# A change to a kernel

A Trainium2 kernel in Tile for eight cores. Each change is traced through the code before it is run; then its result is given, and at the end why.

## The inputs

From the reference program:

~~~python
D_MODEL = 1024
BATCH = 1
SEQ = 1024
DEPTH = 1
MIX_WIDTH = D_MODEL
ATTN_WIDTH = MIX_WIDTH // 2
POOL_WIDTH = MIX_WIDTH - ATTN_WIDTH
HEAD_DIM = 64
N_HEADS = ATTN_WIDTH // HEAD_DIM
POOL_WINDOWS = (2, 4, 8, 16)
N_POOL_GROUPS = len(POOL_WINDOWS)
POOL_GROUP = POOL_WIDTH // N_POOL_GROUPS
D_FF = 4 * D_MODEL
PLE_DIM = 256
Q_BLOCK = 128
LN_EPS = 1e-5
RMS_EPS = 1e-6
DN_ALPHA = float((2 * DEPTH) ** 0.25)
DN_BETA = float((8 * DEPTH) ** -0.25)
PROJ_WIDTH = 3 * ATTN_WIDTH + POOL_WIDTH
kernel_name = "hymba_stickbreak_pool_deepnorm"
_first_inputs = setup_float32
_narrow_inputs = setup_float32
~~~

The reference program's inputs, by name, type and shape, before any split over the cores:

~~~text
x: bfloat16 [1, 1024, 1024]
p: bfloat16 [1, 1, 1024, 256]
emb_ln_g: bfloat16 [1024]
emb_ln_b: bfloat16 [1024]
w_in: bfloat16 [1, 1024, 2048]
attn_out_g: bfloat16 [1, 512]
w_pool: bfloat16 [1, 4, 128, 128]
pool_scale: bfloat16 [1, 512]
w_out: bfloat16 [1, 1024, 1024]
ln1_g: bfloat16 [1, 1024]
ln1_b: bfloat16 [1, 1024]
w_up: bfloat16 [1, 1024, 4096]
w_down: bfloat16 [1, 4096, 1024]
ln2_g: bfloat16 [1, 1024]
ln2_b: bfloat16 [1, 1024]
w_ple: bfloat16 [1, 256, 1024]
w_ple_gate: bfloat16 [1, 1024, 1024]
ln3_g: bfloat16 [1, 1024]
ln3_b: bfloat16 [1, 1024]
~~~

## The kernel

This version passes the check below.

~~~python
import concourse.bass as bass
from concourse import mybir
BF = mybir.dt.bfloat16
F32 = mybir.dt.float32
AF = mybir.ActivationFunctionType
OP = mybir.AluOpType
ALPHA = float(2 ** 0.25)
LN_EPS = 1e-5
RMS_EPS = 1e-6
CORES = [list(range(8))]
ROW = ("core_a", "core_b", "hbm")
def input_shard_spec():
    return {"p": (None, None, ROW, None)}
def kernel(tc, ins, outs):
    nc = tc.nc
    out = outs[0]
    pid = nc.partition_id()
    x = ins["x"][0]
    w_in = ins["w_in"][0]
    w_out = ins["w_out"][0]
    w_up = ins["w_up"][0]
    w_down = ins["w_down"][0]
    w_gate = ins["w_ple_gate"][0]
    w_ple = ins["w_ple"][0]
    cp = tc.alloc_tile_pool(name="const", bufs=1)
    wp = tc.alloc_tile_pool(name="weights", bufs=1)
    sp = tc.alloc_tile_pool(name="work", bufs=1)
    ap = tc.alloc_tile_pool(name="attn", bufs=1)
    pp = tc.alloc_tile_pool(name="psum", bufs=1, space=bass.MemoryType.PSUM)
    def big():
        return pp.tile([128, 1024], F32, name="big", tag="big", bufs=2)
    def tps():
        return pp.tile([128, 8, 128], BF, name="tps", tag="tps", bufs=2)
    def small():
        return pp.tile([128, 512], F32, name="sm", tag="sm", bufs=2)
    ident = cp.tile([128, 128], BF, name="ident")
    nc.gpsimd.memset(ident[:], 0.0)
    nc.gpsimd.affine_select(out=ident[:], in_=ident[:], pattern=[[-1, 128]], compare_op=OP.not_equal,
                            fill=1.0, base=0, channel_multiplier=1)
    mask = cp.tile([128, 128], BF, name="mask")
    nc.gpsimd.memset(mask[:], 0.0)
    nc.gpsimd.affine_select(out=mask[:], in_=mask[:], pattern=[[-1, 128]], compare_op=OP.is_gt,
                            fill=-1e30, base=0, channel_multiplier=1)
    neghalf = cp.tile([128, 8], F32, name="neghalf")
    nc.gpsimd.memset(neghalf[:], -0.5)
    def rsqrt(dst, var, eps):
        nc.gpsimd.tensor_scalar(out=dst, in0=var, scalar1=eps, scalar2=None, op0=OP.add)
        nc.gpsimd.tensor_tensor(out=dst, in0=dst, in1=neghalf[:, 0:dst.shape[1]], op=OP.pow)
    xin = [ap.tile([128, 1024], BF, name="xin", bufs=8) for _ in range(8)]
    xr = x.rearrange("(t p) d -> p t d", p=128)
    wq = ap.tile([128, 8, 4, 64], BF, name="wq")
    w_in_r = w_in.rearrange("(k p) (s h c) -> p k s h c", p=128, s=4, h=8)
    VEC = [("emb_ln_g", 8), ("emb_ln_b", 8), ("ln1_g", 8), ("ln1_b", 8), ("ln2_g", 8), ("ln2_b", 8),
           ("attn_out_g", 4), ("pool_scale", 4)]
    vrows = [ap.tile([16, 128], BF, name="vrows0"), ap.tile([40, 128], BF, name="vrows1")]
    def vload(eng, i):
        name, n = VEC[i]
        r0 = sum(m for _, m in VEC[(0 if i < 2 else 2):i])
        src = ins[name][:] if name.startswith("emb") else ins[name][0]
        eng.dma_start(out=vrows[i >= 2][r0:r0 + n, :], in_=src.rearrange("(k p) -> k p", p=128))
    nc.sync.dma_start(out=xin[0][:], in_=xr[:, 0])
    vload(nc.scalar, 0)
    vload(nc.scalar, 1)
    for sec in range(4):
        nc.sync.dma_start(out=wq[:, :, sec, :],
                          in_=w_in_r[:, :, sec, bass.ds(pid, 1), :].rearrange("p k h c -> p k (h c)"))
    for t in range(1, 8):
        nc.sync.dma_start(out=xin[t][:], in_=xr[:, t])
    for i in range(2, 8):
        vload(nc.sync, i)
    xown = sp.tile([128, 1024], BF, name="xown")
    nc.sync.dma_start(out=xown[:], in_=x[bass.ds(pid * 128, 128), :])
    wpl = cp.tile([64, 8, 128], BF, name="wpl")
    nc.sync.dma_start(out=wpl[:], in_=ins["w_pool"][0].rearrange("g (h c) d -> c (g h) d", h=2))
    pown = sp.tile([128, 256], BF, name="pown")
    nc.sync.dma_start(out=pown[:], in_=ins["p"][0, 0])
    wo = wp.tile([128, 8, 1024], BF, name="wo", tag="wo")
    wu = wp.tile([128, 8, 4096], BF, name="wu", tag="wu")
    wl = wp.tile([128, 2, 1024], BF, name="wl")
    chain = []
    def wload(dst, src):
        i = nc.sync.dma_start(out=dst, in_=src)
        if len(chain) >= 2:
            tc.add_manual_dep(i.ins, chain[-2].ins.name,
                              mybir.DependencyInfo(mybir.DependencyClass.Sync, mybir.DependencyReason.DATA),
                              reason="limit weight loads in flight")
        chain.append(i)
    w_out_r = w_out.rearrange("(k p) n -> p k n", p=128)
    for k in (4, 6, 0, 2):
        wload(wo[:, k:k + 2], w_out_r[:, k:k + 2])
    w_up_r = w_up.rearrange("(k p) n -> p k n", p=128)
    for j in range(16):
        wload(wu[:, :, j * 256:(j + 1) * 256], w_up_r[:, :, j * 256:(j + 1) * 256])
    wload(wl[:], w_ple.rearrange("(k p) n -> p k n", p=128))
    BC = ["emb_ln_g", "emb_ln_b", "ln1_g", "ln1_b", "ln2_g", "ln2_b", "ln3_g", "ln3_b"]
    bc = {}
    for name in BC:
        src = ins[name][:] if name.startswith("emb") else ins[name][0]
        bc[name] = (ap if name.startswith("emb") else cp).tile([128, 1024], BF, name="bc_" + name)
        wload(bc[name][:], src.partition_broadcast(128))
    col = {}
    def vectors(part, names):
        m = sum(n for _, n in names)
        vps = tps()
        nc.tensor.transpose(vps[:, 0, 0:m], vrows[part][:], ident[0:m, 0:m])
        vf = cp.tile([128, m], F32, name="vT%d" % part)
        nc.vector.tensor_copy(out=vf[:], in_=vps[:, 0, 0:m])
        o = 0
        for name, n in names:
            col[name] = vf[:, o:o + n]
            o += n
        return vps, vf
    vps, _ = vectors(0, VEC[:2])
    vb = ap.tile([128, 16], BF, name="vb")
    nc.scalar.copy(out=vb[:], in_=vps[:, 0, 0:16])
    gb = ap.tile([128, 2, 8, 128], BF, name="gb", tag="E", bufs=2)
    nc.vector.tensor_copy(out=gb[:].rearrange("p v k m -> p (v k) m"),
                          in_=vb[:].unsqueeze(2).to_broadcast([128, 16, 128]))
    fold = small()
    for v in range(2):
        for k in range(8):
            nc.tensor.matmul(fold[:, v * 256:(v + 1) * 256], lhsT=gb[:, v, k],
                             rhs=wq[:, k].rearrange("p s c -> p (s c)"), start=(k == 0), stop=(k == 7))
    foldm = ap.tile([128, 256], BF, name="foldm")
    nc.scalar.activation(foldm[:], fold[:, 0:256], AF.Copy, scale=1.0 / 1024)
    foldb = ap.tile([128, 256], F32, name="foldb")
    nc.scalar.copy(out=foldb[:], in_=fold[:, 256:512])
    wqc = ap.tile([128, 8, 256], BF, name="wqc")
    for k in range(8):
        nc.vector.tensor_scalar(out=wqc[:, k], in0=wq[:, k].rearrange("p s c -> p (s c)"),
                                scalar1=col["emb_ln_g"][:, k:k + 1], scalar2=None, op0=OP.mult)
    nc.vector.tensor_tensor(out=wqc[:], in0=wqc[:], in1=foldm[:].unsqueeze(1).to_broadcast([128, 8, 256]),
                            op=OP.subtract)
    ball = ap.tile([128, 4, 3, 128], BF, name="ball", tag="w", bufs=2)
    band = ap.tile([128, 3, 128], BF, name="band")
    def build_bands():
        cnt = ap.tile([128, 128], F32, name="cnt", tag="b", bufs=2)
        nc.gpsimd.iota(cnt[:], pattern=[[1, 128]], base=1, channel_multiplier=0, allow_small_or_imprecise_dtypes=True)
        bandf = ap.tile([128, 128], F32, name="bandf", tag="b", bufs=2)
        for g, w in enumerate((2, 4, 8, 16)):
            nc.gpsimd.memset(ball[:, g, 0:2], 1.0 / w)
            nc.vector.tensor_scalar(out=bandf[:], in0=cnt[:], scalar1=float(w), scalar2=None, op0=OP.min)
            nc.vector.reciprocal(out=bandf[:], in_=bandf[:])
            nc.vector.tensor_copy(out=ball[:, g, 2], in_=bandf[:])
            for m in (0, 2):
                nc.gpsimd.affine_select(out=ball[:, g, m], in_=ball[:, g, m], pattern=[[1, 128]],
                                        compare_op=OP.is_ge, fill=0.0, base=0, channel_multiplier=-1)
                nc.gpsimd.affine_select(out=ball[:, g, m], in_=ball[:, g, m], pattern=[[-1, 128]],
                                        compare_op=OP.is_ge, fill=0.0, base=w - 1, channel_multiplier=1)
            nc.gpsimd.affine_select(out=ball[:, g, 1], in_=ball[:, g, 1], pattern=[[-1, 128]], compare_op=OP.is_ge,
                                    fill=0.0, base=w - 1 - 128, channel_multiplier=1)
        nc.gpsimd.tensor_copy(out=band[:], in_=ball[:, bass.ds(pid // 2, 1)].rearrange("p o m t -> p (o m) t"))
        for m in (0, 2):
            nc.vector.tensor_tensor(out=band[:, m], in0=band[:, m], in1=ident[:], op=OP.subtract)
    qkT = ap.tile([128, 1024], BF, name="qkT")
    kT0 = ap.tile([128, 1024], BF, name="kT0")
    nc.gpsimd.memset(kT0[64:128, :].bitcast(F32), 0.0)
    qkvu = ap.tile([128, 8, 256], BF, name="qkvu")
    send_d = ap.tile([64, 8, 128], BF, name="send_d")
    send_o = ap.tile([128, 8, 64], BF, name="send_o")
    xTs, rstds, ws = {}, {}, {}
    def load_norm(t):
        tp = tps()
        for k in range(8):
            nc.tensor.transpose(tp[:, k], xin[t][:, k * 128:(k + 1) * 128], ident[:])
        xTs[t] = ap.tile([128, 8, 128], BF, name="xTa", bufs=2)
        nc.scalar.copy(out=xTs[t][:], in_=tp[:])
        st = ap.tile([128, 2, 6], F32, name="sta", bufs=3)
        for h in range(2):
            nc.vector.bn_stats(out=st[:, h], in_=xin[t][:, h * 512:(h + 1) * 512])
        mv = ap.tile([128, 2], F32, name="mva", bufs=3)
        nc.vector.bn_aggr(out=mv[:], in_=st[:])
        rstds[t] = ap.tile([128, 1], F32, name="rstda", bufs=4)
        rsqrt(rstds[t][:], mv[:, 1:2], LN_EPS)
    def project(t):
        pq = small()
        for k in range(8):
            nc.tensor.matmul(pq[:, 0:256], lhsT=xTs[t][:, k], rhs=wqc[:, k], start=(k == 0), stop=(k == 7))
        nc.vector.scalar_tensor_tensor(out=qkvu[:, t], in0=pq[:, 0:256], scalar=rstds[t][:], in1=foldb[:],
                                       op0=OP.mult, op1=OP.add)
        tq = tps()
        nc.tensor.transpose(tq[:, 0], qkvu[:, t, 0:128], ident[:])
        nc.tensor.transpose(tq[:, 1], qkvu[:, t, 64:192], ident[:])
        cs = slice(t * 128, (t + 1) * 128)
        nc.vector.tensor_copy(out=qkT[:, cs], in_=tq[:, 0])
        nc.vector.tensor_copy(out=kT0[0:64, cs], in_=tq[0:64, 1])
    def pooldiff(t):
        pd = small()
        nc.tensor.matmul(pd[0:64, 0:128], lhsT=qkvu[:, t, 192:256], rhs=band[:, 2 if t == 0 else 0],
                         start=True, stop=(t == 0))
        if t > 0:
            nc.tensor.matmul(pd[0:64, 0:128], lhsT=qkvu[:, t - 1, 192:256], rhs=band[:, 1], start=False, stop=True)
        nc.scalar.copy(out=send_d[:, t], in_=pd[0:64, 0:128])
    def scores(t):
        N = 128 * (t + 1)
        z = big()
        for c0 in range(0, N, 512):
            c1 = min(N, c0 + 512)
            nc.tensor.matmul(z[:, c0:c1], lhsT=qkT[:, t * 128:(t + 1) * 128], rhs=kT0[:, c0:c1], start=True,
                             stop=(c1 != N))
        nc.tensor.matmul(z[:, N - 128:N], lhsT=ident[:], rhs=mask[:], start=False, stop=True)
        b = ap.tile([128, 1024], F32, name="b", bufs=2)
        E = ap.tile([128, 1025], F32, name="E", tag="E", bufs=2)
        w = ap.tile([128, 1024], BF, name="w", tag="w", bufs=2)
        nc.gpsimd.memset(E[:, N:N + 1], 1.0)
        parts = [(0, N)] if N <= 512 else [(N // 256 * 128, N), (0, N // 256 * 128)]
        for lo, hi in parts:
            nc.scalar.activation(b[:, lo:hi], z[:, lo:hi], AF.Sigmoid, scale=-0.125)
        for lo, hi in parts:
            rb = b[:, lo:hi][:, ::-1]
            nc.vector.tensor_tensor_scan(E[:, lo:hi][:, ::-1], rb, rb, 1.0 if hi == N else E[:, hi:hi + 1],
                                         OP.mult, OP.bypass)
            nc.gpsimd.tensor_tensor(out=w[:, lo:hi], in0=E[:, lo + 1:hi + 1], in1=E[:, lo:hi], op=OP.subtract)
        ws[t] = w
    def attend(t):
        w = ws[t]
        tw = tps()
        for kb in reversed(range(t + 1)):
            nc.tensor.transpose(tw[:, kb], w[:, kb * 128:(kb + 1) * 128], ident[:])
        wT = ap.tile([128, 8, 128], BF, name="wT", bufs=2)
        nc.scalar.copy(out=wT[:, 0:t + 1], in_=tw[:, 0:t + 1])
        po = small()
        for kb in range(t + 1):
            nc.tensor.matmul(po[:, 0:64], lhsT=wT[:, kb], rhs=qkvu[:, kb, 128:192], start=(kb == 0), stop=(kb == t))
        sq = ap.tile([128, 64], BF, name="sq", bufs=2)
        ss = ap.tile([128, 1], F32, name="ss", bufs=2)
        nc.scalar.activation(sq[:], po[:, 0:64], AF.Square, scale=0.125, accum_out=ss[:])
        rr = ap.tile([128, 1], F32, name="rr", bufs=2)
        rsqrt(rr[:], ss[:], RMS_EPS)
        return nc.vector.tensor_scalar(out=send_o[:, t], in0=po[:, 0:64], scalar1=rr[:], scalar2=None, op0=OP.mult)
    rcv_d = sp.tile([64, 8, 128], BF, name="rcv_d")
    rcv_o = sp.tile([128, 8, 64], BF, name="rcv_o")
    ET = mybir.EngineType
    with tc.manual_schedule(engines={ET.PE, ET.Activation, ET.DVE, ET.Pool}):
        load_norm(0)
        load_norm(1)
        build_bands()
        project(0)
        load_norm(2)
        project(1)
        pooldiff(0)
        order = [1, 2, 3, 4, 7, 6, 5, 0]
        ready = 1
        for n, t in enumerate(order):
            while ready < min(7, t + 1):
                ready += 1
                if ready + 1 < 8:
                    load_norm(ready + 1)
                if ready == t:
                    pass
                project(ready)
                pooldiff(ready - 1)
                if ready == 7:
                    pooldiff(7)
            scores(t)
            if n > 0:
                attend(order[n - 1])
        vectors(1, VEC[2:])
        last_o = attend(order[-1])
    with tc.collective(replica_groups=CORES, shared_outs=[rcv_d[:]], sems=1) as cc:
        (r,) = cc.sems
        n = cc.remote_dma_broadcast_einops(rcv_d[:], send_d[:], remote_sem=r, rearrange="R p S f -> S p R f")
        cc.wait_inc(r, n, acquire=[rcv_d[:]])
    with tc.collective(replica_groups=CORES, shared_outs=[rcv_o[:]], sems=1) as cc:
        (r,) = cc.sems
        n = cc.remote_dma_broadcast_einops(rcv_o[:], send_o[:], remote_sem=r, rearrange="R p S f -> S p R f")
        cc.wait_inc(r, n, acquire=[rcv_o[:]])
    def stats(src):
        st = sp.tile([128, 2, 6], F32, name="st", bufs=2)
        for h in range(2):
            nc.vector.bn_stats(out=st[:, h], in_=src[:, h * 512:(h + 1) * 512])
        mv = sp.tile([128, 2], F32, name="mv", bufs=2)
        nc.vector.bn_aggr(out=mv[:], in_=st[:])
        rstd = sp.tile([128, 1], F32, name="rstd", bufs=2)
        rsqrt(rstd[:], mv[:, 1:2], LN_EPS)
        return mv, rstd
    def norm(dst, src, mv, rstd):
        nc.vector.tensor_scalar(out=dst, in0=src, scalar1=mv[:, 0:1], scalar2=rstd[:], op0=OP.subtract, op1=OP.mult)
    def affine(dst, nrm, g, b):
        nc.gpsimd.tensor_tensor(out=dst, in0=nrm, in1=bc[g][:], op=OP.mult)
        nc.gpsimd.tensor_tensor(out=dst, in0=dst, in1=bc[b][:], op=OP.add)
    mv, rstd = stats(xown)
    nx = sp.tile([128, 1024], BF, name="nx")
    norm(nx[:], xown[:], mv, rstd)
    res = sp.tile([128, 1024], F32, name="res")
    affine(res[:], nx[:], "emb_ln_g", "emb_ln_b")
    ap.release()
    dp = tc.alloc_tile_pool(name="wdown", bufs=1, reuse_waits="tile")
    wd = dp.tile([128, 32, 1024], BF, name="wd")
    wg = wp.tile([128, 8, 1024], BF, name="wg", tag="wo")
    w_down_r = w_down.rearrange("(k p) n -> p k n", p=128)
    for j in range(16):
        wload(wd[:, 2 * j:2 * j + 2], w_down_r[:, 2 * j:2 * j + 2])
    w_gate_r = w_gate.rearrange("(k p) n -> p k n", p=128)
    for k in range(0, 8, 2):
        wload(wg[:, k:k + 2], w_gate_r[:, k:k + 2])
    yT = sp.tile([128, 4, 128], BF, name="yT")
    py = small()
    for g in range(4):
        for h in range(2):
            nc.tensor.matmul(py[:, g * 128:(g + 1) * 128], lhsT=wpl[:, 2 * g + h], rhs=rcv_d[:, 2 * g + h],
                             start=(h == 0), stop=(h == 1))
    for g in range(4):
        nc.vector.tensor_scalar(out=yT[:, g], in0=py[:, g * 128:(g + 1) * 128],
                                scalar1=col["pool_scale"][:, g:g + 1], scalar2=None, op0=OP.mult)
    pm = big()
    for h in range(2):
        for g in range(4):
            nc.tensor.matmul(pm[:, h * 512:(h + 1) * 512], lhsT=yT[:, g], rhs=wo[:, 4 + g, h * 512:(h + 1) * 512],
                             start=(g == 0), stop=False)
    tpp = tps()
    for k in range(2):
        nc.tensor.transpose(tpp[:, k], pown[:, k * 128:(k + 1) * 128], ident[:])
    pT = sp.tile([128, 2, 128], BF, name="pT")
    nc.vector.tensor_copy(out=pT[:], in_=tpp[:, 0:2])
    pl = big()
    for h in range(2):
        for k in range(2):
            nc.tensor.matmul(pl[:, h * 512:(h + 1) * 512], lhsT=pT[:, k], rhs=wl[:, k, h * 512:(h + 1) * 512],
                             start=(k == 0), stop=(k == 1))
    ple = sp.tile([128, 1024], BF, name="ple")
    nc.scalar.copy(out=ple[:], in_=pl[:])
    to = tps()
    rof = rcv_o[:].rearrange("p r f -> p (r f)")
    for k in range(4):
        nc.tensor.transpose(to[:, k], rof[:, k * 128:(k + 1) * 128], ident[:])
    oT = sp.tile([128, 4, 128], BF, name="oT")
    for k in range(4):
        nc.vector.tensor_scalar(out=oT[:, k], in0=to[:, k], scalar1=col["attn_out_g"][:, k:k + 1],
                                scalar2=None, op0=OP.mult)
    for h in range(2):
        for k in range(4):
            nc.tensor.matmul(pm[:, h * 512:(h + 1) * 512], lhsT=oT[:, k], rhs=wo[:, k, h * 512:(h + 1) * 512],
                             start=False, stop=(k == 3))
    def add_ln(ps, g, b):
        r = sp.tile([128, 1024], F32, name="r")
        for h in range(2):
            hs = slice(h * 512, (h + 1) * 512)
            nc.vector.scalar_tensor_tensor(out=r[:, hs], in0=res[:, hs], scalar=ALPHA, in1=ps[:, hs],
                                           op0=OP.mult, op1=OP.add)
        mv, rstd = stats(r)
        nrm = sp.tile([128, 1024], BF, name="nrm")
        for h in range(2):
            hs = slice(h * 512, (h + 1) * 512)
            norm(nrm[:, hs], r[:, hs], mv, rstd)
        tn = tps()
        xT = sp.tile([128, 8, 128], BF, name="xT")
        for k in range(8):
            nc.tensor.transpose(tn[:, k], nrm[:, k * 128:(k + 1) * 128], ident[:])
        for k in range(8):
            if k % 2:
                nc.scalar.activation(xT[:, k], tn[:, k], AF.Identity, bias=col[b][:, k:k + 1],
                                     scale=col[g][:, k:k + 1])
            else:
                nc.vector.tensor_scalar(out=xT[:, k], in0=tn[:, k], scalar1=col[g][:, k:k + 1],
                                        scalar2=col[b][:, k:k + 1], op0=OP.mult, op1=OP.add)
        affine(res[:], nrm[:], g, b)
        return xT
    x1T = add_ln(pm, "ln1_g", "ln1_b")
    hT = sp.tile([128, 32, 128], BF, name="hT")
    for j in range(4):
        ph = big()
        for f in range(8):
            ff = j * 8 + f
            for k in range(8):
                nc.tensor.matmul(ph[:, f * 128:(f + 1) * 128], lhsT=wu[:, k, ff * 128:(ff + 1) * 128], rhs=x1T[:, k],
                                 start=(k == 0), stop=(k == 7))
        for h in range(2):
            rl = sp.tile([128, 512], BF, name="rl", bufs=2)
            nc.scalar.activation(rl[:], ph[:, h * 512:(h + 1) * 512], AF.Relu)
            dst = hT[:, j * 8 + h * 4:j * 8 + h * 4 + 4].rearrange("p a b -> p (a b)")
            nc.vector.tensor_tensor(out=dst, in0=rl[:], in1=rl[:], op=OP.mult)
    pdn = big()
    for k in range(32):
        for h in range(2):
            nc.tensor.matmul(pdn[:, h * 512:(h + 1) * 512], lhsT=hT[:, k], rhs=wd[:, k, h * 512:(h + 1) * 512],
                             start=(k == 0), stop=(k == 31))
    x2T = add_ln(pdn, "ln2_g", "ln2_b")
    pg = big()
    r3 = sp.tile([128, 1024], F32, name="r")
    for h in range(2):
        hs = slice(h * 512, (h + 1) * 512)
        for k in range(8):
            nc.tensor.matmul(pg[:, hs], lhsT=x2T[:, k], rhs=wg[:, k, hs], start=(k == 0), stop=(k == 7))
        sg = sp.tile([128, 512], BF, name="sg", tag="rl", bufs=2)
        nc.scalar.activation(sg[:], pg[:, hs], AF.Sigmoid)
        sgm = sp.tile([128, 512], BF, name="sgm", bufs=2)
        nc.vector.tensor_tensor(out=sgm[:], in0=sg[:], in1=ple[:, hs], op=OP.mult)
        nc.vector.scalar_tensor_tensor(out=r3[:, hs], in0=res[:, hs], scalar=ALPHA, in1=sgm[:],
                                       op0=OP.mult, op1=OP.add)
    mv, rstd = stats(r3)
    n3 = sp.tile([128, 1024], BF, name="nrm")
    norm(n3[:], r3[:], mv, rstd)
    y = sp.tile([128, 1024], BF, name="nx")
    nc.vector.tensor_tensor(out=y[:], in0=n3[:], in1=bc["ln3_g"][:], op=OP.mult)
    nc.vector.tensor_tensor(out=y[:], in0=y[:], in1=bc["ln3_b"][:], op=OP.add)
    every = wp.tile([128, 8, 1024], BF, name="every", tag="wu")
    with tc.collective(replica_groups=CORES, shared_outs=[every[:]], sems=1) as cc:
        (r,) = cc.sems
        n = cc.remote_dma_broadcast_einops(every[:], y[:], remote_sem=r, repeat="R p f -> S p R f")
        cc.wait_inc(r, n, acquire=[every[:]])
    nc.sync.dma_start(out=out[0].rearrange("(r p) f -> p r f", p=128), in_=every[:])
    for pool in (pp, dp, sp, wp, cp):
        pool.release()
~~~

## The check

Each version is built for the chip and then run in the instruction-level simulator with its race detector on. The run must end, and the outputs must be finite and agree with the reference within bounds. A version can fail by a data race, a semaphore race, a deadlock, NaN or inf, wrong values, a read of memory that it has not written, or a refusal by the build. The simulator fills memory that was never written with NaN and refuses most reads of bytes that still belong to an earlier tile. Tile gives a tile its slot at its first write; tiles of one tag take their slots in the order in which the code first writes them, while other ready work may be reordered; a deadlock over slots is found when the kernel is built. The race detector takes semaphore waits and drains, with what follows from them, as order. Queue order serves between TensorE's matmuls and transposes, except in the row-tile case below; on another engine it does not order a compute instruction's write after an earlier compute instruction's read, whatever the distance. It also counts as data races, when nothing orders them, two engines on one PSUM bank and 32-partition quadrant, reads included; two matmuls from different row tiles of one tiling mode into one bank and quadrant; and two Pool instructions in which different Q7 cores both read or both write the same 16 partitions, the cores being counted from each operand's start partition. A wait on an engine's compute instruction covers its earlier compute instructions. Most reads of SBUF or PSUM bytes last written under another tensor's name are refused, padding included.

## Change 1, to the kernel above

~~~diff
--- before.py
+++ after.py
@@ -33,22 +33,22 @@
         return pp.tile([128, 8, 128], BF, name="tps", tag="tps", bufs=2)
     def small():
         return pp.tile([128, 512], F32, name="sm", tag="sm", bufs=2)
+    warm = cp.tile([128, 512], BF, name="warm")
+    nc.vector.memset(warm[:], 0.0)
+    dum = cp.tile([128, 1], F32, name="dum")
+    nc.scalar.activation(dum[:], warm[:, 0:1], AF.Sigmoid)
     ident = cp.tile([128, 128], BF, name="ident")
     nc.gpsimd.memset(ident[:], 0.0)
     nc.gpsimd.affine_select(out=ident[:], in_=ident[:], pattern=[[-1, 128]], compare_op=OP.not_equal,
                             fill=1.0, base=0, channel_multiplier=1)
-    mask = cp.tile([128, 128], BF, name="mask")
-    nc.gpsimd.memset(mask[:], 0.0)
-    nc.gpsimd.affine_select(out=mask[:], in_=mask[:], pattern=[[-1, 128]], compare_op=OP.is_gt,
-                            fill=-1e30, base=0, channel_multiplier=1)
     neghalf = cp.tile([128, 8], F32, name="neghalf")
     nc.gpsimd.memset(neghalf[:], -0.5)
     def rsqrt(dst, var, eps):
         nc.gpsimd.tensor_scalar(out=dst, in0=var, scalar1=eps, scalar2=None, op0=OP.add)
-        nc.gpsimd.tensor_tensor(out=dst, in0=dst, in1=neghalf[:, 0:dst.shape[1]], op=OP.pow)
+        return nc.gpsimd.tensor_tensor(out=dst, in0=dst, in1=neghalf[:, 0:dst.shape[1]], op=OP.pow)
     xin = [ap.tile([128, 1024], BF, name="xin", bufs=8) for _ in range(8)]
     xr = x.rearrange("(t p) d -> p t d", p=128)
-    wq = ap.tile([128, 8, 4, 64], BF, name="wq")
+    wq = ap.tile([128, 8, 4, 64], BF, name="wq", tag="b", bufs=3)
     w_in_r = w_in.rearrange("(k p) (s h c) -> p k s h c", p=128, s=4, h=8)
     VEC = [("emb_ln_g", 8), ("emb_ln_b", 8), ("ln1_g", 8), ("ln1_b", 8), ("ln2_g", 8), ("ln2_b", 8),
            ("attn_out_g", 4), ("pool_scale", 4)]
@@ -58,18 +58,43 @@
         r0 = sum(m for _, m in VEC[(0 if i < 2 else 2):i])
         src = ins[name][:] if name.startswith("emb") else ins[name][0]
         eng.dma_start(out=vrows[i >= 2][r0:r0 + n, :], in_=src.rearrange("(k p) -> k p", p=128))
-    nc.sync.dma_start(out=xin[0][:], in_=xr[:, 0])
+    def wqload(eng, sec):
+        eng.dma_start(out=wq[:, :, sec, :],
+                      in_=w_in_r[:, :, sec, bass.ds(pid, 1), :].rearrange("p k h c -> p k (h c)"))
+    xown = sp.tile([128, 1024], BF, name="xown")
+    nc.sync.dma_start(out=xown[:], in_=x[bass.ds(pid * 128, 128), :])
     vload(nc.scalar, 0)
     vload(nc.scalar, 1)
-    for sec in range(4):
-        nc.sync.dma_start(out=wq[:, :, sec, :],
-                          in_=w_in_r[:, :, sec, bass.ds(pid, 1), :].rearrange("p k h c -> p k (h c)"))
-    for t in range(1, 8):
+    wqload(nc.sync, 0)
+    wqload(nc.scalar, 2)
+    wqload(nc.sync, 1)
+    wqload(nc.scalar, 3)
+    for t in range(4):
         nc.sync.dma_start(out=xin[t][:], in_=xr[:, t])
+    def stats(src):
+        st = sp.tile([128, 2, 6], F32, name="st", bufs=2)
+        for h in range(2):
+            nc.vector.bn_stats(out=st[:, h], in_=src[:, h * 512:(h + 1) * 512])
+        mv = sp.tile([128, 2], F32, name="mv", bufs=2)
+        nc.vector.bn_aggr(out=mv[:], in_=st[:])
+        rstd = sp.tile([128, 1], F32, name="rstd", bufs=2)
+        i = rsqrt(rstd[:], mv[:, 1:2], LN_EPS)
+        return mv, rstd, i
+    def dep(a, b, why):
+        tc.add_manual_dep(a.ins, b.ins.name,
+                          mybir.DependencyInfo(mybir.DependencyClass.Sync, mybir.DependencyReason.DATA), reason=why)
+    mv0, rstd0, stat_i = stats(xown)
+    rstds = ap.tile([128, 8, 1], F32, name="rstds")
+    with tc.collective(replica_groups=CORES, shared_outs=[rstds[:]], sems=1) as cc:
+        (r,) = cc.sems
+        n = cc.remote_dma_broadcast_einops(rstds[:], rstd0[:], remote_sem=r, repeat="R p f -> S p R f")
+        cc.wait_inc(r, n, acquire=[rstds[:]])
+    for t in range(4, 8):
+        i = nc.sync.dma_start(out=xin[t][:], in_=xr[:, t])
+        if t == 4:
+            dep(i, stat_i, "the statistics travel first")
     for i in range(2, 8):
         vload(nc.sync, i)
-    xown = sp.tile([128, 1024], BF, name="xown")
-    nc.sync.dma_start(out=xown[:], in_=x[bass.ds(pid * 128, 128), :])
     wpl = cp.tile([64, 8, 128], BF, name="wpl")
     nc.sync.dma_start(out=wpl[:], in_=ins["w_pool"][0].rearrange("g (h c) d -> c (g h) d", h=2))
     pown = sp.tile([128, 256], BF, name="pown")
@@ -81,23 +106,62 @@
     def wload(dst, src):
         i = nc.sync.dma_start(out=dst, in_=src)
         if len(chain) >= 2:
-            tc.add_manual_dep(i.ins, chain[-2].ins.name,
-                              mybir.DependencyInfo(mybir.DependencyClass.Sync, mybir.DependencyReason.DATA),
-                              reason="limit weight loads in flight")
+            dep(i, chain[-2], "limit weight loads in flight")
         chain.append(i)
+        return i
+    BC = ["emb_ln_g", "emb_ln_b", "ln1_g", "ln1_b", "ln2_g", "ln2_b", "ln3_g", "ln3_b"]
+    bc = {}
+    def bcload(name):
+        src = ins[name][:] if name.startswith("emb") else ins[name][0]
+        bc[name] = (ap if name.startswith("emb") else cp).tile([128, 1024], BF, name="bc_" + name)
+        wload(bc[name][:], src.partition_broadcast(128))
+    bcload(BC[0])
+    bcload(BC[1])
     w_out_r = w_out.rearrange("(k p) n -> p k n", p=128)
     for k in (4, 6, 0, 2):
         wload(wo[:, k:k + 2], w_out_r[:, k:k + 2])
+    wload(wl[:], w_ple.rearrange("(k p) n -> p k n", p=128))
     w_up_r = w_up.rearrange("(k p) n -> p k n", p=128)
-    for j in range(16):
-        wload(wu[:, :, j * 256:(j + 1) * 256], w_up_r[:, :, j * 256:(j + 1) * 256])
-    wload(wl[:], w_ple.rearrange("(k p) n -> p k n", p=128))
-    BC = ["emb_ln_g", "emb_ln_b", "ln1_g", "ln1_b", "ln2_g", "ln2_b", "ln3_g", "ln3_b"]
-    bc = {}
-    for name in BC:
-        src = ins[name][:] if name.startswith("emb") else ins[name][0]
-        bc[name] = (ap if name.startswith("emb") else cp).tile([128, 1024], BF, name="bc_" + name)
-        wload(bc[name][:], src.partition_broadcast(128))
+    def upload(j):
+        return wload(wu[:, :, j * 256:(j + 1) * 256], w_up_r[:, :, j * 256:(j + 1) * 256])
+    for j in range(5):
+        upload(j)
+    ball = ap.tile([128, 4, 3, 128], BF, name="ball")
+    band = ap.tile([128, 3, 128], BF, name="band")
+    mask = cp.tile([128, 128], BF, name="mask")
+    qkT = ap.tile([128, 1024], BF, name="qkT")
+    kT0 = ap.tile([128, 1024], BF, name="kT0")
+    def build_bands():
+        cnt = ap.tile([128, 128], F32, name="cnt", tag="b", bufs=3)
+        nc.gpsimd.iota(cnt[:], pattern=[[1, 128]], base=1, channel_multiplier=0, allow_small_or_imprecise_dtypes=True)
+        inv = ap.tile([128, 128], F32, name="inv", tag="b", bufs=3)
+        nc.vector.reciprocal(out=inv[:], in_=cnt[:])
+        for g, w in enumerate((2, 4, 8, 16)):
+            nc.vector.memset(ball[:, g, 0:2], 1.0 / w)
+            nc.vector.tensor_scalar(out=ball[:, g, 2], in0=inv[:], scalar1=1.0 / w, scalar2=None, op0=OP.max)
+        for g, w in enumerate((2, 4, 8, 16)):
+            for m in (0, 2):
+                nc.gpsimd.affine_select(out=ball[:, g, m], in_=ball[:, g, m], pattern=[[1, 128]],
+                                        compare_op=OP.is_ge, fill=0.0, base=0, channel_multiplier=-1)
+                nc.gpsimd.affine_select(out=ball[:, g, m], in_=ball[:, g, m], pattern=[[-1, 128]],
+                                        compare_op=OP.is_ge, fill=0.0, base=w - 1, channel_multiplier=1)
+            nc.gpsimd.affine_select(out=ball[:, g, 1], in_=ball[:, g, 1], pattern=[[-1, 128]], compare_op=OP.is_ge,
+                                    fill=0.0, base=w - 1 - 128, channel_multiplier=1)
+        nc.gpsimd.memset(mask[:], 0.0)
+        nc.gpsimd.affine_select(out=mask[:], in_=mask[:], pattern=[[-1, 128]], compare_op=OP.is_gt,
+                                fill=-1e30, base=0, channel_multiplier=1)
+        nc.gpsimd.tensor_copy(out=band[:], in_=ball[:, bass.ds(pid // 2, 1)].rearrange("p o m t -> p (o m) t"))
+        for m in (0, 2):
+            nc.gpsimd.tensor_tensor(out=band[:, m], in0=band[:, m], in1=ident[:], op=OP.subtract)
+    qkvu = ap.tile([128, 8, 256], BF, name="qkvu")
+    send_d = ap.tile([64, 8, 128], BF, name="send_d")
+    send_o = ap.tile([128, 8, 64], BF, name="send_o")
+    oraw = ap.tile([128, 8, 64], F32, name="oraw")
+    ss = ap.tile([128, 8], F32, name="ss")
+    rr = ap.tile([128, 8], F32, name="rr")
+    foldb = ap.tile([128, 256], F32, name="foldb")
+    wqc = ap.tile([128, 8, 256], BF, name="wqc")
+    xTs, ws, wTs = {}, {}, {}
     col = {}
     def vectors(part, names):
         m = sum(n for _, n in names)
@@ -109,75 +173,43 @@
         for name, n in names:
             col[name] = vf[:, o:o + n]
             o += n
-        return vps, vf
-    vps, _ = vectors(0, VEC[:2])
-    vb = ap.tile([128, 16], BF, name="vb")
-    nc.scalar.copy(out=vb[:], in_=vps[:, 0, 0:16])
-    gb = ap.tile([128, 2, 8, 128], BF, name="gb", tag="E", bufs=2)
-    nc.vector.tensor_copy(out=gb[:].rearrange("p v k m -> p (v k) m"),
-                          in_=vb[:].unsqueeze(2).to_broadcast([128, 16, 128]))
-    fold = small()
-    for v in range(2):
-        for k in range(8):
-            nc.tensor.matmul(fold[:, v * 256:(v + 1) * 256], lhsT=gb[:, v, k],
-                             rhs=wq[:, k].rearrange("p s c -> p (s c)"), start=(k == 0), stop=(k == 7))
-    foldm = ap.tile([128, 256], BF, name="foldm")
-    nc.scalar.activation(foldm[:], fold[:, 0:256], AF.Copy, scale=1.0 / 1024)
-    foldb = ap.tile([128, 256], F32, name="foldb")
-    nc.scalar.copy(out=foldb[:], in_=fold[:, 256:512])
-    wqc = ap.tile([128, 8, 256], BF, name="wqc")
-    for k in range(8):
-        nc.vector.tensor_scalar(out=wqc[:, k], in0=wq[:, k].rearrange("p s c -> p (s c)"),
-                                scalar1=col["emb_ln_g"][:, k:k + 1], scalar2=None, op0=OP.mult)
-    nc.vector.tensor_tensor(out=wqc[:], in0=wqc[:], in1=foldm[:].unsqueeze(1).to_broadcast([128, 8, 256]),
-                            op=OP.subtract)
-    ball = ap.tile([128, 4, 3, 128], BF, name="ball", tag="w", bufs=2)
-    band = ap.tile([128, 3, 128], BF, name="band")
-    def build_bands():
-        cnt = ap.tile([128, 128], F32, name="cnt", tag="b", bufs=2)
-        nc.gpsimd.iota(cnt[:], pattern=[[1, 128]], base=1, channel_multiplier=0, allow_small_or_imprecise_dtypes=True)
-        bandf = ap.tile([128, 128], F32, name="bandf", tag="b", bufs=2)
-        for g, w in enumerate((2, 4, 8, 16)):
-            nc.gpsimd.memset(ball[:, g, 0:2], 1.0 / w)
-            nc.vector.tensor_scalar(out=bandf[:], in0=cnt[:], scalar1=float(w), scalar2=None, op0=OP.min)
-            nc.vector.reciprocal(out=bandf[:], in_=bandf[:])
-            nc.vector.tensor_copy(out=ball[:, g, 2], in_=bandf[:])
-            for m in (0, 2):
-                nc.gpsimd.affine_select(out=ball[:, g, m], in_=ball[:, g, m], pattern=[[1, 128]],
-                                        compare_op=OP.is_ge, fill=0.0, base=0, channel_multiplier=-1)
-                nc.gpsimd.affine_select(out=ball[:, g, m], in_=ball[:, g, m], pattern=[[-1, 128]],
-                                        compare_op=OP.is_ge, fill=0.0, base=w - 1, channel_multiplier=1)
-            nc.gpsimd.affine_select(out=ball[:, g, 1], in_=ball[:, g, 1], pattern=[[-1, 128]], compare_op=OP.is_ge,
-                                    fill=0.0, base=w - 1 - 128, channel_multiplier=1)
-        nc.gpsimd.tensor_copy(out=band[:], in_=ball[:, bass.ds(pid // 2, 1)].rearrange("p o m t -> p (o m) t"))
-        for m in (0, 2):
-            nc.vector.tensor_tensor(out=band[:, m], in0=band[:, m], in1=ident[:], op=OP.subtract)
-    qkT = ap.tile([128, 1024], BF, name="qkT")
-    kT0 = ap.tile([128, 1024], BF, name="kT0")
-    nc.gpsimd.memset(kT0[64:128, :].bitcast(F32), 0.0)
-    qkvu = ap.tile([128, 8, 256], BF, name="qkvu")
-    send_d = ap.tile([64, 8, 128], BF, name="send_d")
-    send_o = ap.tile([128, 8, 64], BF, name="send_o")
-    xTs, rstds, ws = {}, {}, {}
-    def load_norm(t):
+    def warmup(n):
+        wps = big()
+        for i in range(n):
+            nc.tensor.matmul(wps[:, 0:512], lhsT=warm[:, 0:128], rhs=warm[:], start=True, stop=True)
+    def fold_in():
+        gb = ap.tile([128, 2, 8, 128], BF, name="gb", tag="E", bufs=3)
+        for k in range(8):
+            nc.scalar.activation(gb[:, 0, k], warm[:, 0:128], AF.Identity, bias=col["emb_ln_g"][:, k:k + 1])
+        nc.vector.tensor_copy(out=gb[:, 1], in_=col["emb_ln_b"].unsqueeze(2).to_broadcast([128, 8, 128]))
+        fold = small()
+        wqf = wq[:].rearrange("p k s c -> p k (s c)")
+        for k in range(8):
+            nc.tensor.matmul(fold[:, 0:256], lhsT=gb[:, 0, k], rhs=wqf[:, k], start=(k == 0), stop=(k == 7))
+        foldm = ap.tile([128, 256], BF, name="foldm")
+        nc.scalar.activation(foldm[:], fold[:, 0:256], AF.Copy, scale=1.0 / 1024)
+        for k in range(8):
+            nc.tensor.matmul(fold[:, 256:512], lhsT=gb[:, 1, k], rhs=wqf[:, k], start=(k == 0), stop=(k == 7))
+        for k in range(8):
+            nc.vector.tensor_scalar(out=wqc[:, k], in0=wqf[:, k], scalar1=col["emb_ln_g"][:, k:k + 1], scalar2=None,
+                                    op0=OP.mult)
+        for k in (0, 4):
+            nc.vector.tensor_tensor(out=wqc[:, k:k + 4], in0=wqc[:, k:k + 4],
+                                    in1=foldm[:].unsqueeze(1).to_broadcast([128, 4, 256]), op=OP.subtract)
+        nc.scalar.copy(out=foldb[:], in_=fold[:, 256:512])
+    def load_x(t):
         tp = tps()
         for k in range(8):
             nc.tensor.transpose(tp[:, k], xin[t][:, k * 128:(k + 1) * 128], ident[:])
-        xTs[t] = ap.tile([128, 8, 128], BF, name="xTa", bufs=2)
+        xTs[t] = ap.tile([128, 8, 128], BF, name="xTa", bufs=4)
         nc.scalar.copy(out=xTs[t][:], in_=tp[:])
-        st = ap.tile([128, 2, 6], F32, name="sta", bufs=3)
-        for h in range(2):
-            nc.vector.bn_stats(out=st[:, h], in_=xin[t][:, h * 512:(h + 1) * 512])
-        mv = ap.tile([128, 2], F32, name="mva", bufs=3)
-        nc.vector.bn_aggr(out=mv[:], in_=st[:])
-        rstds[t] = ap.tile([128, 1], F32, name="rstda", bufs=4)
-        rsqrt(rstds[t][:], mv[:, 1:2], LN_EPS)
     def project(t):
         pq = small()
         for k in range(8):
             nc.tensor.matmul(pq[:, 0:256], lhsT=xTs[t][:, k], rhs=wqc[:, k], start=(k == 0), stop=(k == 7))
-        nc.vector.scalar_tensor_tensor(out=qkvu[:, t], in0=pq[:, 0:256], scalar=rstds[t][:], in1=foldb[:],
+        nc.vector.scalar_tensor_tensor(out=qkvu[:, t], in0=pq[:, 0:256], scalar=rstds[:, t], in1=foldb[:],
                                        op0=OP.mult, op1=OP.add)
+    def qk(t):
         tq = tps()
         nc.tensor.transpose(tq[:, 0], qkvu[:, t, 0:128], ident[:])
         nc.tensor.transpose(tq[:, 1], qkvu[:, t, 64:192], ident[:])
@@ -191,7 +223,7 @@
         if t > 0:
             nc.tensor.matmul(pd[0:64, 0:128], lhsT=qkvu[:, t - 1, 192:256], rhs=band[:, 1], start=False, stop=True)
         nc.scalar.copy(out=send_d[:, t], in_=pd[0:64, 0:128])
-    def scores(t):
+    def scores(t, np=None):
         N = 128 * (t + 1)
         z = big()
         for c0 in range(0, N, 512):
@@ -199,11 +231,13 @@
             nc.tensor.matmul(z[:, c0:c1], lhsT=qkT[:, t * 128:(t + 1) * 128], rhs=kT0[:, c0:c1], start=True,
                              stop=(c1 != N))
         nc.tensor.matmul(z[:, N - 128:N], lhsT=ident[:], rhs=mask[:], start=False, stop=True)
-        b = ap.tile([128, 1024], F32, name="b", bufs=2)
-        E = ap.tile([128, 1025], F32, name="E", tag="E", bufs=2)
-        w = ap.tile([128, 1024], BF, name="w", tag="w", bufs=2)
+        b = ap.tile([128, 1024], F32, name="b", bufs=3)
+        E = ap.tile([128, 1025], F32, name="E", tag="E", bufs=3)
+        w = ap.tile([128, 1024], BF, name="w", tag="w", bufs=4)
         nc.gpsimd.memset(E[:, N:N + 1], 1.0)
-        parts = [(0, N)] if N <= 512 else [(N // 256 * 128, N), (0, N // 256 * 128)]
+        np = np or (1 if N <= 512 else 2)
+        cuts = [N * i // np // 128 * 128 for i in range(np)] + [N]
+        parts = [(cuts[i], cuts[i + 1]) for i in reversed(range(np))]
         for lo, hi in parts:
             nc.scalar.activation(b[:, lo:hi], z[:, lo:hi], AF.Sigmoid, scale=-0.125)
         for lo, hi in parts:
@@ -212,78 +246,80 @@
                                          OP.mult, OP.bypass)
             nc.gpsimd.tensor_tensor(out=w[:, lo:hi], in0=E[:, lo + 1:hi + 1], in1=E[:, lo:hi], op=OP.subtract)
         ws[t] = w
-    def attend(t):
+    def wtrans(t):
         w = ws[t]
         tw = tps()
         for kb in reversed(range(t + 1)):
             nc.tensor.transpose(tw[:, kb], w[:, kb * 128:(kb + 1) * 128], ident[:])
-        wT = ap.tile([128, 8, 128], BF, name="wT", bufs=2)
+        wT = ap.tile([128, 8, 128], BF, name="wT", bufs=3)
         nc.scalar.copy(out=wT[:, 0:t + 1], in_=tw[:, 0:t + 1])
+        wTs[t] = wT
+    def attend(t):
         po = small()
         for kb in range(t + 1):
-            nc.tensor.matmul(po[:, 0:64], lhsT=wT[:, kb], rhs=qkvu[:, kb, 128:192], start=(kb == 0), stop=(kb == t))
+            nc.tensor.matmul(po[:, 0:64], lhsT=wTs[t][:, kb], rhs=qkvu[:, kb, 128:192], start=(kb == 0),
+                             stop=(kb == t))
         sq = ap.tile([128, 64], BF, name="sq", bufs=2)
-        ss = ap.tile([128, 1], F32, name="ss", bufs=2)
-        nc.scalar.activation(sq[:], po[:, 0:64], AF.Square, scale=0.125, accum_out=ss[:])
-        rr = ap.tile([128, 1], F32, name="rr", bufs=2)
-        rsqrt(rr[:], ss[:], RMS_EPS)
-        return nc.vector.tensor_scalar(out=send_o[:, t], in0=po[:, 0:64], scalar1=rr[:], scalar2=None, op0=OP.mult)
+        nc.scalar.activation(sq[:], po[:, 0:64], AF.Square, scale=0.125, accum_out=ss[:, t:t + 1])
+        nc.scalar.copy(out=oraw[:, t], in_=po[:, 0:64])
     rcv_d = sp.tile([64, 8, 128], BF, name="rcv_d")
     rcv_o = sp.tile([128, 8, 64], BF, name="rcv_o")
-    ET = mybir.EngineType
-    with tc.manual_schedule(engines={ET.PE, ET.Activation, ET.DVE, ET.Pool}):
-        load_norm(0)
-        load_norm(1)
-        build_bands()
-        project(0)
-        load_norm(2)
-        project(1)
-        pooldiff(0)
-        order = [1, 2, 3, 4, 7, 6, 5, 0]
-        ready = 1
-        for n, t in enumerate(order):
-            while ready < min(7, t + 1):
-                ready += 1
-                if ready + 1 < 8:
-                    load_norm(ready + 1)
-                if ready == t:
-                    pass
-                project(ready)
-                pooldiff(ready - 1)
-                if ready == 7:
-                    pooldiff(7)
-            scores(t)
-            if n > 0:
-                attend(order[n - 1])
-        vectors(1, VEC[2:])
-        last_o = attend(order[-1])
-    with tc.collective(replica_groups=CORES, shared_outs=[rcv_d[:]], sems=1) as cc:
-        (r,) = cc.sems
-        n = cc.remote_dma_broadcast_einops(rcv_d[:], send_d[:], remote_sem=r, rearrange="R p S f -> S p R f")
-        cc.wait_inc(r, n, acquire=[rcv_d[:]])
-    with tc.collective(replica_groups=CORES, shared_outs=[rcv_o[:]], sems=1) as cc:
-        (r,) = cc.sems
-        n = cc.remote_dma_broadcast_einops(rcv_o[:], send_o[:], remote_sem=r, rearrange="R p S f -> S p R f")
-        cc.wait_inc(r, n, acquire=[rcv_o[:]])
-    def stats(src):
-        st = sp.tile([128, 2, 6], F32, name="st", bufs=2)
-        for h in range(2):
-            nc.vector.bn_stats(out=st[:, h], in_=src[:, h * 512:(h + 1) * 512])
-        mv = sp.tile([128, 2], F32, name="mv", bufs=2)
-        nc.vector.bn_aggr(out=mv[:], in_=st[:])
-        rstd = sp.tile([128, 1], F32, name="rstd", bufs=2)
-        rsqrt(rstd[:], mv[:, 1:2], LN_EPS)
-        return mv, rstd
+    nx = sp.tile([128, 1024], BF, name="nx")
+    res = sp.tile([128, 1024], F32, name="res")
     def norm(dst, src, mv, rstd):
         nc.vector.tensor_scalar(out=dst, in0=src, scalar1=mv[:, 0:1], scalar2=rstd[:], op0=OP.subtract, op1=OP.mult)
     def affine(dst, nrm, g, b):
         nc.gpsimd.tensor_tensor(out=dst, in0=nrm, in1=bc[g][:], op=OP.mult)
         nc.gpsimd.tensor_tensor(out=dst, in0=dst, in1=bc[b][:], op=OP.add)
-    mv, rstd = stats(xown)
-    nx = sp.tile([128, 1024], BF, name="nx")
-    norm(nx[:], xown[:], mv, rstd)
-    res = sp.tile([128, 1024], F32, name="res")
-    affine(res[:], nx[:], "emb_ln_g", "emb_ln_b")
+    ET = mybir.EngineType
+    with tc.manual_schedule(engines={ET.PE, ET.Activation, ET.DVE, ET.Pool}):
+        build_bands()
+        nc.gpsimd.memset(kT0[64:128, :].bitcast(F32), 0.0)
+        warmup(14)
+        vectors(0, VEC[:2])
+        fold_in()
+        load_x(0)
+        load_x(1)
+        for i in range(11):
+            if i + 2 < 8:
+                load_x(i + 2)
+            if i < 8:
+                project(i)
+            if 0 <= i - 2 < 8:
+                wtrans(i - 2)
+            if i < 8:
+                qk(i)
+            if 0 <= i - 3 < 8:
+                attend(i - 3)
+            if i < 8:
+                pooldiff(i)
+                scores(i, 4 if i == 7 else None)
+            if i == 1:
+                norm(nx[:], xown[:], mv0, rstd0)
+            if i == 3:
+                nc.gpsimd.tensor_tensor(out=res[:], in0=nx[:], in1=bc["emb_ln_g"][:], op=OP.mult)
+            if i == 4:
+                nc.gpsimd.tensor_tensor(out=res[:], in0=res[:], in1=bc["emb_ln_b"][:], op=OP.add)
+            if i == 7:
+                vectors(1, VEC[2:])
+        rsqrt(rr[:, 0:7], ss[:, 0:7], RMS_EPS)
+        nc.vector.tensor_tensor(out=send_o[:, 0:7], in0=oraw[:, 0:7],
+                                in1=rr[:, 0:7].unsqueeze(2).to_broadcast([128, 7, 64]), op=OP.mult)
+        attend(7)
+        rsqrt(rr[:, 7:8], ss[:, 7:8], RMS_EPS)
+        last_o = nc.vector.tensor_scalar(out=send_o[:, 7], in0=oraw[:, 7], scalar1=rr[:, 7:8], scalar2=None,
+                                         op0=OP.mult)
+    with tc.collective(replica_groups=CORES, shared_outs=[rcv_d[:], rcv_o[:]], sems=2) as cc:
+        rd, ro = cc.sems
+        n = cc.remote_dma_broadcast_einops(rcv_d[:], send_d[:], remote_sem=rd, rearrange="R p S f -> S p R f")
+        m = cc.remote_dma_broadcast_einops(rcv_o[:], send_o[:], remote_sem=ro, rearrange="R p S f -> S p R f")
+        cc.wait_inc(rd, n, acquire=[rcv_d[:]])
+        cc.wait_inc(ro, m, acquire=[rcv_o[:]])
+    dep(upload(5), last_o, "the heads travel first")
+    for j in range(6, 16):
+        upload(j)
+    for name in BC[2:]:
+        bcload(name)
     ap.release()
     dp = tc.alloc_tile_pool(name="wdown", bufs=1, reuse_waits="tile")
     wd = dp.tile([128, 32, 1024], BF, name="wd")
@@ -333,18 +369,18 @@
             nc.tensor.matmul(pm[:, h * 512:(h + 1) * 512], lhsT=oT[:, k], rhs=wo[:, k, h * 512:(h + 1) * 512],
                              start=False, stop=(k == 3))
     def add_ln(ps, g, b):
-        r = sp.tile([128, 1024], F32, name="r")
+        r = dp.tile([128, 1024], F32, name="r")
         for h in range(2):
             hs = slice(h * 512, (h + 1) * 512)
             nc.vector.scalar_tensor_tensor(out=r[:, hs], in0=res[:, hs], scalar=ALPHA, in1=ps[:, hs],
                                            op0=OP.mult, op1=OP.add)
-        mv, rstd = stats(r)
-        nrm = sp.tile([128, 1024], BF, name="nrm")
+        mv, rstd, _ = stats(r)
+        nrm = dp.tile([128, 1024], BF, name="nrm")
         for h in range(2):
             hs = slice(h * 512, (h + 1) * 512)
             norm(nrm[:, hs], r[:, hs], mv, rstd)
         tn = tps()
-        xT = sp.tile([128, 8, 128], BF, name="xT")
+        xT = dp.tile([128, 8, 128], BF, name="xT")
         for k in range(8):
             nc.tensor.transpose(tn[:, k], nrm[:, k * 128:(k + 1) * 128], ident[:])
         for k in range(8):
@@ -357,7 +393,7 @@
         affine(res[:], nrm[:], g, b)
         return xT
     x1T = add_ln(pm, "ln1_g", "ln1_b")
-    hT = sp.tile([128, 32, 128], BF, name="hT")
+    hT = dp.tile([128, 32, 128], BF, name="hT")
     for j in range(4):
         ph = big()
         for f in range(8):
@@ -366,7 +402,7 @@
                 nc.tensor.matmul(ph[:, f * 128:(f + 1) * 128], lhsT=wu[:, k, ff * 128:(ff + 1) * 128], rhs=x1T[:, k],
                                  start=(k == 0), stop=(k == 7))
         for h in range(2):
-            rl = sp.tile([128, 512], BF, name="rl", bufs=2)
+            rl = dp.tile([128, 512], BF, name="rl", bufs=2)
             nc.scalar.activation(rl[:], ph[:, h * 512:(h + 1) * 512], AF.Relu)
             dst = hT[:, j * 8 + h * 4:j * 8 + h * 4 + 4].rearrange("p a b -> p (a b)")
             nc.vector.tensor_tensor(out=dst, in0=rl[:], in1=rl[:], op=OP.mult)
@@ -377,19 +413,19 @@
                              start=(k == 0), stop=(k == 31))
     x2T = add_ln(pdn, "ln2_g", "ln2_b")
     pg = big()
-    r3 = sp.tile([128, 1024], F32, name="r")
+    r3 = dp.tile([128, 1024], F32, name="r")
     for h in range(2):
         hs = slice(h * 512, (h + 1) * 512)
         for k in range(8):
             nc.tensor.matmul(pg[:, hs], lhsT=x2T[:, k], rhs=wg[:, k, hs], start=(k == 0), stop=(k == 7))
-        sg = sp.tile([128, 512], BF, name="sg", tag="rl", bufs=2)
+        sg = dp.tile([128, 512], BF, name="sg", tag="rl", bufs=2)
         nc.scalar.activation(sg[:], pg[:, hs], AF.Sigmoid)
-        sgm = sp.tile([128, 512], BF, name="sgm", bufs=2)
+        sgm = dp.tile([128, 512], BF, name="sgm", bufs=2)
         nc.vector.tensor_tensor(out=sgm[:], in0=sg[:], in1=ple[:, hs], op=OP.mult)
         nc.vector.scalar_tensor_tensor(out=r3[:, hs], in0=res[:, hs], scalar=ALPHA, in1=sgm[:],
                                        op0=OP.mult, op1=OP.add)
-    mv, rstd = stats(r3)
-    n3 = sp.tile([128, 1024], BF, name="nrm")
+    mv, rstd, _ = stats(r3)
+    n3 = dp.tile([128, 1024], BF, name="nrm")
     norm(n3[:], r3[:], mv, rstd)
     y = sp.tile([128, 1024], BF, name="nx")
     nc.vector.tensor_tensor(out=y[:], in0=n3[:], in1=bc["ln3_g"][:], op=OP.mult)
~~~

### Trace

1. Hunks in diff order:
- `warm`, `dum` in `cp`; `mask` moved; `rsqrt` returns its pow; `wq` joins tag `b`, now `bufs=3`.
- Loads: `xown` first, `wq` sections over the SP and ACT queues, `xin` split 4+4; `stats`, `dep` moved up; new collective into `rstds` [128,8,1]; xin[4] depends on `stat_i`.
- Weight order: two emb broadcasts, `wo`, `wl`, five slices of `wu`; the rest later.
- Bands rewritten with `inv`; `ball` gets its own tag; `oraw`, `ss`, `rr` become whole tiles.
- Fold moved into `fold_in`; `warmup(14)` on a `big` tile; `load_norm` becomes `load_x`; `qk` split out.
- `scores` gains `np`; `attend` split into `wtrans` and `attend`; tags E=3, w=4, wT=3, xTa=4.
- Main loop is `range(11)`; `nx` and `res` move into it; two head collectives become one with two semaphores.
- Late tiles (`r`, `nrm`, `xT`, `hT`, `rl`, `sgm`) move from `sp` to `dp`.

2. Does SBUF still fit? Bytes per partition, padded to 32. `cp`: 1024+32+256+32+2048+256+12288+64+160 = 16160. `wp`: 16384+65536+4096 = 86016. `sp`: xown 2048, st/mv/rstd 256, pown 512, rcv 3072, nx 2048, res 4096, yT 1024, pT 512, ple 2048, oT 1024 = 16640. `ap`: xin 16384, vrows 512, b 12288, rstds 32, emb broadcasts 4096, ball 3072, band 768, qkT 2048, kT0 2048, qkvu 4096, send 3072, oraw 2048, ss and rr 64, foldb 1024, wqc 4096, E 3×4128 = 12384, foldm 512, xTa 8192, w 8192, wT 6144, sq 256 = 91328. Total 210144, against about 212992 usable by the Trainium skill's SBUF page. The same sum for the kernel before the change is 15104+86016+37120+74368 = 212608, so the new peak is smaller. `dp` is 65536+4096+2048+2048+8192+2048+2048 = 86016, below `ap`'s 91328. It fits.

3. Does PSUM fit? `big` 2×2 banks, `tps` 2×1, `small` 2×1: eight banks, and no tag grew.

4. Who writes `warm`? `nc.vector.memset(warm[:], 0.0)` covers all 512 columns, before `dum`, `warmup` and `fold_in`. The warm-up matmul is [128,128] by [128,512] into 512 fp32 columns, one bank, each `start=True`. Nothing reads `wps`; its slot is released after the last matmul. Closed.

5. Is the new `rstds` right? Core c computes `stats(xown)` over rows c·128 to c·128+127. `repeat="R p f -> S p R f"` turns [128,1] into [128,8,1], the pattern the final `every` collective uses for row blocks `(r p)`. So `rstds[:, t]` belongs to `xin[t]`. `project` takes `scalar=rstds[:, t]`, shape [128,1] fp32, a legal pointer scalar. The wait `cc.wait_inc(r, n, acquire=[rstds[:]])` precedes its use in code order. How the builder signals readiness to peers is not printed; the call form matches its other collectives apart from size and pool.

6. Can `dep(i, stat_i, ...)` stall SP forever? `stat_i` needs `xown`, the first SP load, and `neghalf`, a Pool memset. Neither needs xin[4]. No cycle.

7. Tag `b`, three slots: wq, cnt, inv, then b0 on wq's slot. wq's last readers are the second fold group and the `wqc` scaling, both in `fold_in`, before `scores(0)`. b1 takes cnt's, b2 inv's, both finished in `build_bands`. Tag `E`: gb, E0, E1, then E2 on gb's slot, after the fold. Every reuse waits on work earlier in code. `memset(E[:, N:N+1])` is the first write, and the scans fill 0..N, all that is read. Closed.

8. Fold in one bank: ACT reads `fold[:, 0:256]` into `foldm` while PE is next to write `fold[:, 256:512]`. Is that a collision? Tile serializes same-bank pairs of two engines within a tensor. Does the second `start` spoil the first half? By the Trainium skill's PSUM page `first_mm` clears bits over the bank, not data, and the first group is already complete. `gb[:, 0, k]` is Identity(0 + g), `gb[:, 1]` the bias broadcast, so foldm is the column mean of g·W and foldb is the bias product. `wqc` is subtracted in two halves covering k 0..7. Right.

9. Bands: `inv` = 1/(t+1); max with 1/w equals 1/min(t+1, w), the old value. `memset(ball[:, g, 0:2])` plus column 2 writes all of `ball` before the selects. `band - ident` on Pool reads SBUF only. `mask` is filled before `scores`.

10. Loop by hand. i=0: load_x(2), project(0), qk(0), pooldiff(0) with band 2, scores(0). xTa holds 0,1,2 in four slots. i=3: load_x(5) takes x1's slot, released by project(1); project(3), wtrans(1), qk(3), attend(0), pooldiff(3), scores(3). i=4: w4 takes w0's slot, which wtrans(0) read at i=2. i=7: scores(7, 4) has cuts 0,256,512,768,1024; the scan seeds from E[:, hi] written by the previous part. i=9: wtrans(7), attend(6). i=10: attend(7).

11. Then `attend(7)` is called again after the loop. Is the repeat harmful? `wTs[7]` is still that tile, and no later wT is allocated. It rewrites `ss[:, 7:8]` and `oraw[:, 7]` with the same inputs. Would `accum_out` add to the old sum? In the passing code each `ss` began as an unwritten [128,1] tile, with no clear between calls, and gave a correct norm; an add into memory would have been a read of bytes that the tile had not written, and a carried accumulator would have given wrong rows. So it overwrites. The repeat costs time only. The rewrite is ordered by Tile, and `rsqrt(rr[:, 7:8], ss[:, 7:8])` follows it.

12. Deadlock in the manual schedule? Engine order is code order, so a cycle needs a dependency on later code. wtrans(i-2) needs w from scores(i-2), two trips earlier; attend(i-3) needs wT from the previous trip; `tps` and `small` slots wait on ACT or DVE reads already placed. All point backwards. `vectors(1)` needs vrows1, loaded on SP ahead of `upload(5)`. The emb broadcasts for `res` at i=3 and 4 also precede it in the chain. No cycle.

13. `dep(upload(5), last_o, ...)`: nothing needed for `last_o` is loaded after upload(5). upload(6) waits on chain[-2], upload(4), and may overtake; the slices of `wu` are disjoint. Each reader of `wu` and of `bc` follows its load in code. Closed.

14. Norm of heads: `rsqrt(rr[:, 0:7], ...)` uses `neghalf[:, 0:7]`, width 7 of 8. The [128,7,64] product and column 7 fill all of `send_o`. ss is the sum of (o/8)², the mean over 64. Right.

15. Head collective: `rd` counts only the d broadcast and `ro` only the o broadcast, with separate counts n and m; no wait can be met by the other's increments. `send_d` is filled for t 0..7 by pooldiff.

16. `nx`, `res`: norm at i=1 uses mv0 and rstd0, whose slots (`bufs=2`) are wanted again only by the third `stats`. res = nx·g, then +b, as `affine` did. `dp` tiles are written before being read, over `ap` bytes with `reuse_waits="tile"`.

17. Forecast: no fault was found. The riskiest new access is the remote write into `rstds`, closed by `cc.wait_inc(r, n, acquire=[rstds[:]])` and by the rank-to-row match; the doubled `attend(7)` is redundant but idempotent. A pass is expected, the remaining doubt lying in the unprinted builder behaviour of the small early collective.

Verdict before the run: it passes the check (chance of passing: 83 in 100).

### Result

The version passed the check.

## Why change 1 passed

A near version was refused by the build:

~~~text
ValueError: Not enough space for pool "attn" with 93.1875 kb per partition, max_allocated=0 in MemoryType.SB. There was 71.8125 kb per partition left
Pool allocated at kernel.py:34
~~~

From that version to this one:

~~~diff
--- before.py
+++ after.py
@@ -49,5 +49,5 @@
     xin = [ap.tile([128, 1024], BF, name="xin", bufs=8) for _ in range(8)]
     xr = x.rearrange("(t p) d -> p t d", p=128)
-    wq = ap.tile([128, 8, 4, 64], BF, name="wq")
+    wq = ap.tile([128, 8, 4, 64], BF, name="wq", tag="b", bufs=3)
     w_in_r = w_in.rearrange("(k p) (s h c) -> p k s h c", p=128, s=4, h=8)
     VEC = [("emb_ln_g", 8), ("emb_ln_b", 8), ("ln1_g", 8), ("ln1_b", 8), ("ln2_g", 8), ("ln2_b", 8),
@@ -370,5 +370,5 @@
                              start=False, stop=(k == 3))
     def add_ln(ps, g, b):
-        r = sp.tile([128, 1024], F32, name="r")
+        r = dp.tile([128, 1024], F32, name="r")
         for h in range(2):
             hs = slice(h * 512, (h + 1) * 512)
@@ -376,10 +376,10 @@
                                            op0=OP.mult, op1=OP.add)
         mv, rstd, _ = stats(r)
-        nrm = sp.tile([128, 1024], BF, name="nrm")
+        nrm = dp.tile([128, 1024], BF, name="nrm")
         for h in range(2):
             hs = slice(h * 512, (h + 1) * 512)
             norm(nrm[:, hs], r[:, hs], mv, rstd)
         tn = tps()
-        xT = sp.tile([128, 8, 128], BF, name="xT")
+        xT = dp.tile([128, 8, 128], BF, name="xT")
         for k in range(8):
             nc.tensor.transpose(tn[:, k], nrm[:, k * 128:(k + 1) * 128], ident[:])
@@ -394,5 +394,5 @@
         return xT
     x1T = add_ln(pm, "ln1_g", "ln1_b")
-    hT = sp.tile([128, 32, 128], BF, name="hT")
+    hT = dp.tile([128, 32, 128], BF, name="hT")
     for j in range(4):
         ph = big()
@@ -403,5 +403,5 @@
                                  start=(k == 0), stop=(k == 7))
         for h in range(2):
-            rl = sp.tile([128, 512], BF, name="rl", bufs=2)
+            rl = dp.tile([128, 512], BF, name="rl", bufs=2)
             nc.scalar.activation(rl[:], ph[:, h * 512:(h + 1) * 512], AF.Relu)
             dst = hT[:, j * 8 + h * 4:j * 8 + h * 4 + 4].rearrange("p a b -> p (a b)")
@@ -414,17 +414,17 @@
     x2T = add_ln(pdn, "ln2_g", "ln2_b")
     pg = big()
-    r3 = sp.tile([128, 1024], F32, name="r")
+    r3 = dp.tile([128, 1024], F32, name="r")
     for h in range(2):
         hs = slice(h * 512, (h + 1) * 512)
         for k in range(8):
             nc.tensor.matmul(pg[:, hs], lhsT=x2T[:, k], rhs=wg[:, k, hs], start=(k == 0), stop=(k == 7))
-        sg = sp.tile([128, 512], BF, name="sg", tag="rl", bufs=2)
+        sg = dp.tile([128, 512], BF, name="sg", tag="rl", bufs=2)
         nc.scalar.activation(sg[:], pg[:, hs], AF.Sigmoid)
-        sgm = sp.tile([128, 512], BF, name="sgm", bufs=2)
+        sgm = dp.tile([128, 512], BF, name="sgm", bufs=2)
         nc.vector.tensor_tensor(out=sgm[:], in0=sg[:], in1=ple[:, hs], op=OP.mult)
         nc.vector.scalar_tensor_tensor(out=r3[:, hs], in0=res[:, hs], scalar=ALPHA, in1=sgm[:],
                                        op0=OP.mult, op1=OP.add)
     mv, rstd, _ = stats(r3)
-    n3 = sp.tile([128, 1024], BF, name="nrm")
+    n3 = dp.tile([128, 1024], BF, name="nrm")
     norm(n3[:], r3[:], mv, rstd)
     y = sp.tile([128, 1024], BF, name="nx")
~~~

The place most likely to break is the space for pool "attn". It has to sit beside `const`, `weights` and `work` until `ap.release()`. Two lines keep it right: `wq = ap.tile([128, 8, 4, 64], BF, name="wq", tag="b", bufs=3)` and the late tiles drawn from `dp`, such as `hT = dp.tile([128, 32, 128], BF, name="hT")`. `dp` is allocated only after that release.

The deciding rule is in the message: a pool needs its bytes free at once. The near version asked for 93.1875 kb, which is 95424 bytes: the trace's 91328 plus 4096 for a separate `wq`. It had 71.8125 kb, or 73536 bytes, so it was 21888 short.

Moving `r`, `nrm`, `xT`, `hT`, `rl` and `sgm` out of `sp` frees 4096+2048+2048+8192+2048+2048 = 20480. Sharing tag `b` saves 4096. Together that is 24576, which leaves 2688 to spare. By this count the moves alone would stay 1408 short, and sharing alone 17792 short (neither run).

Sharing is safe because the tag's three slots hold `wq`, `cnt` and `inv` together, and `wq` is last read in `fold_in()`, which comes before `scores(0)` writes the tag's fourth tile, the first one named `b`.

On a chip. No chip run of this version is shown, and a pass in the simulator leaves that open.

The trace in hindsight. The forecast was right. Step 2 decided it: its pool sum of 91328 matches the message exactly once `wq`'s 4096 is added back. Its other pools, 16160+86016+16640, plus the near version's 20480 and the 73536 left, put the limit at 212832, so the "about 212992" was 160 high and the spare is 2688.

Step 7 guessed which slot each `b` tile takes; its closing holds for any slot. Step 5 left peer readiness to unseen builder lines, and step 11 took the overwriting by `accum_out` from the passing code. The run settles both in the simulator. The wait in step 5 runs nothing by itself: later accesses to `rstds` wait for the count.

To carry over. When deeper buffering is added to one pool, sum the pools alive together in bytes, with padding. Then check that each tile moved to a later pool, or to a shared tag, is used only after the old holder's last read.
